# Rework of the start-up and V projection: engine split of the first weight unit, load order, PSUM bank choice and later waits before the first attention pair

A Trainium2 kernel in raw Bass, reviewed for correctness before it was run.

## The reference

~~~python
import math
import jax, jax.numpy as jnp
from jax import lax
import numpy as np
D_MODEL = 1024
BATCH = 1
SEQ = 512
DEPTH = 2
HEAD_DIM = 64
N_A_LAYERS = DEPTH // 2
N_B_LAYERS = DEPTH - N_A_LAYERS
FOX_HEADS = D_MODEL // HEAD_DIM
SWA_Q_HEADS = D_MODEL // HEAD_DIM
SWA_KV_HEADS = SWA_Q_HEADS // 8
SWA_GROUP = SWA_Q_HEADS // SWA_KV_HEADS
WINDOW = 128
Q_BLOCK = 128
D_FF = 4 * D_MODEL
N_BUCKETS = 32
REL_MAX_DIST = 128
NORM_EPS = 1e-6
kernel_name = "yoco_fox_swa_sink_hybrid"
def _rmsnorm(x, g):
    xf = x.astype(jnp.float32)
    y = xf * lax.rsqrt(jnp.mean(xf * xf, axis=-1, keepdims=True) + NORM_EPS)
    return (y * g.astype(jnp.float32)).astype(x.dtype)
def _t5_causal_bucket(dist):
    n = np.maximum(dist, 0)
    max_exact = N_BUCKETS // 2
    large = max_exact + (np.log(np.maximum(n, 1) / max_exact)
                         / np.log(REL_MAX_DIST / max_exact)
                         * (N_BUCKETS - max_exact)).astype(np.int32)
    large = np.minimum(large, N_BUCKETS - 1)
    return np.where(n < max_exact, n, large).astype(np.int32)
def _sq_relu_mlp(h, w_up, w_down):
    u = h @ w_up
    return (jnp.square(jax.nn.relu(u))) @ w_down
def _fox_attention(h, w_in, b_f, g_q, g_k, w_out):
    bsz, seq, _ = h.shape
    hw = FOX_HEADS * HEAD_DIM
    proj = h @ w_in
    q = _rmsnorm(proj[..., :hw].reshape(bsz, seq, FOX_HEADS, HEAD_DIM), g_q)
    k = _rmsnorm(proj[..., hw:2 * hw].reshape(bsz, seq, FOX_HEADS, HEAD_DIM), g_k)
    v = proj[..., 2 * hw:3 * hw].reshape(bsz, seq, FOX_HEADS, HEAD_DIM)
    log_f = jax.nn.log_sigmoid(proj[..., 3 * hw:].astype(jnp.float32)
                               + b_f.astype(jnp.float32))
    c = jnp.cumsum(log_f, axis=1).transpose(0, 2, 1)
    scale = HEAD_DIM ** -0.5
    outs = []
    for blk in range(seq // Q_BLOCK):
        t0, t1 = blk * Q_BLOCK, (blk + 1) * Q_BLOCK
        s = jnp.einsum('bqhd,bkhd->bhqk', q[:, t0:t1], k[:, :t1]).astype(jnp.float32) * scale
        s = s + c[:, :, t0:t1, None] - c[:, :, None, :t1]
        mask = np.arange(t1)[None, :] <= np.arange(t0, t1)[:, None]
        s = jnp.where(mask, s, -jnp.inf)
        p = jax.nn.softmax(s, axis=-1).astype(v.dtype)
        outs.append(jnp.einsum('bhqk,bkhd->bqhd', p, v[:, :t1]))
    o = jnp.concatenate(outs, axis=1).reshape(bsz, seq, hw)
    return o @ w_out
def _shared_kv(h, g_kv, w_kv, g_k):
    bsz, seq, _ = h.shape
    kvw = SWA_KV_HEADS * HEAD_DIM
    kv = _rmsnorm(h, g_kv) @ w_kv
    k = _rmsnorm(kv[..., :kvw].reshape(bsz, seq, SWA_KV_HEADS, HEAD_DIM), g_k)
    v = kv[..., kvw:].reshape(bsz, seq, SWA_KV_HEADS, HEAD_DIM)
    return k, v
def _band(x):
    bsz, seq = x.shape[:2]
    xb = x.reshape(bsz, seq // WINDOW, WINDOW, *x.shape[2:])
    prev = jnp.pad(xb[:, :-1], ((0, 0), (1, 0), (0, 0), (0, 0), (0, 0)))
    return jnp.concatenate([prev, xb], axis=2)
def _swa_sink_attention(h, w_q, g_q, k_band, v_band, sinks, rel_bias, w_out):
    bsz, seq, _ = h.shape
    nblk = seq // WINDOW
    q = _rmsnorm((h @ w_q).reshape(bsz, seq, SWA_Q_HEADS, HEAD_DIM), g_q)
    qb = q.reshape(bsz, nblk, WINDOW, SWA_KV_HEADS, SWA_GROUP, HEAD_DIM)
    s = jnp.einsum('bnqkgd,bnjkd->bnkgqj', qb, k_band).astype(jnp.float32) * (HEAD_DIM ** -0.5)
    dist = np.arange(WINDOW)[:, None] + WINDOW - np.arange(2 * WINDOW)[None, :]
    bias = rel_bias.astype(jnp.float32)[_t5_causal_bucket(dist)]
    bias = bias.transpose(2, 0, 1).reshape(SWA_KV_HEADS, SWA_GROUP, WINDOW, 2 * WINDOW)
    s = s + bias[None, None]
    valid = (dist >= 0) & (dist < WINDOW)
    blk_ok = (np.arange(nblk)[:, None] > 0) | (np.arange(2 * WINDOW)[None, :] >= WINDOW)
    mask = valid[None, :, :] & blk_ok[:, None, :]
    s = jnp.where(mask[None, :, None, None], s, -jnp.inf)
    sink = jnp.broadcast_to(
        sinks.astype(jnp.float32).reshape(1, 1, SWA_KV_HEADS, SWA_GROUP, 1, 1),
        s.shape[:-1] + (1,))
    p = jax.nn.softmax(jnp.concatenate([s, sink], axis=-1), axis=-1)[..., :-1]
    o = jnp.einsum('bnkgqj,bnjkd->bnqkgd', p.astype(v_band.dtype), v_band)
    return o.reshape(bsz, seq, SWA_Q_HEADS * HEAD_DIM) @ w_out
def setup_inputs(seed: int = 0) -> dict:
    key = jax.random.key(seed)
    ks = jax.random.split(key, 20)
    f32 = jnp.float32
    hw = FOX_HEADS * HEAD_DIM
    qw = SWA_Q_HEADS * HEAD_DIM
    kvw = SWA_KV_HEADS * HEAD_DIM
    def nrm(k, shape, fan_in):
        return jax.random.normal(k, shape, f32) * (fan_in ** -0.5)
    def gain(k, shape):
        return 1.0 + 0.05 * jax.random.normal(k, shape, f32)
    return {
        "x": jax.random.normal(ks[0], (BATCH, SEQ, D_MODEL), f32),
        "g_attn": gain(ks[1], (DEPTH, D_MODEL)),
        "g_mlp": gain(ks[2], (DEPTH, D_MODEL)),
        "w_in_a": nrm(ks[3], (N_A_LAYERS, D_MODEL, 3 * hw + FOX_HEADS), D_MODEL),
        "b_f": 3.0 + 0.5 * jax.random.normal(ks[4], (N_A_LAYERS, FOX_HEADS), f32),
        "gq_a": gain(ks[5], (N_A_LAYERS, HEAD_DIM)),
        "gk_a": gain(ks[6], (N_A_LAYERS, HEAD_DIM)),
        "w_out_a": nrm(ks[7], (N_A_LAYERS, hw, D_MODEL), hw),
        "g_kv": gain(ks[8], (D_MODEL,)),
        "w_kv": nrm(ks[9], (D_MODEL, 2 * kvw), D_MODEL),
        "gk_b": gain(ks[10], (HEAD_DIM,)),
        "w_q_b": nrm(ks[11], (N_B_LAYERS, D_MODEL, qw), D_MODEL),
        "gq_b": gain(ks[12], (N_B_LAYERS, HEAD_DIM)),
        "sinks": 0.5 * jax.random.normal(ks[13], (N_B_LAYERS, SWA_Q_HEADS), f32),
        "rel_bias": 0.2 * jax.random.normal(ks[14], (N_BUCKETS, SWA_Q_HEADS), f32),
        "w_out_b": nrm(ks[15], (N_B_LAYERS, qw, D_MODEL), qw),
        "w_up": nrm(ks[16], (DEPTH, D_MODEL, D_FF), D_MODEL),
        "w_down": nrm(ks[17], (DEPTH, D_FF, D_MODEL), D_FF),
    }
def reference(x, g_attn, g_mlp, w_in_a, b_f, gq_a, gk_a, w_out_a, g_kv, w_kv, gk_b,
              w_q_b, gq_b, sinks, rel_bias, w_out_b, w_up, w_down):
    h = x
    k_band = None
    v_band = None
    for layer in range(DEPTH):
        if layer < N_A_LAYERS:
            a = layer
            h = h + _fox_attention(_rmsnorm(h, g_attn[layer]), w_in_a[a], b_f[a],
                                   gq_a[a], gk_a[a], w_out_a[a])
        else:
            b = layer - N_A_LAYERS
            if b == 0:
                k_sh, v_sh = _shared_kv(h, g_kv, w_kv, gk_b)
                k_band, v_band = _band(k_sh), _band(v_sh)
            h = h + _swa_sink_attention(_rmsnorm(h, g_attn[layer]), w_q_b[b], gq_b[b],
                                        k_band, v_band, sinks[b], rel_bias, w_out_b[b])
        h = h + _sq_relu_mlp(_rmsnorm(h, g_mlp[layer]), w_up[layer], w_down[layer])
    return h
_drawn_inputs = setup_inputs
def setup_inputs(seed=0):
    import zlib
    import numpy as np
    out = dict(_drawn_inputs(seed))
    spreads = {}
    factors = {'gq_a': 3.57,
     'gk_a': 3.5,
     'g_kv': 5.081,
     'gk_b': 8.0,
     'gq_b': 8.0,
     'sinks': 64.0,
     'rel_bias': 3.375}
    for name, (base, spread) in spreads.items():
        noise = np.random.default_rng([zlib.crc32(name.encode()), seed]).standard_normal(out[name].shape)
        drawn = base * np.exp(spread * noise) if base else spread * noise
        out[name] = __import__('jax').numpy.asarray(drawn.astype(out[name].dtype))
    for name, factor in factors.items():
        out[name] = (out[name] * factor).astype(out[name].dtype)
    return out
~~~

## The kernel before

This version passed the check below.

Parts that the change does not touch are left out, as marked.

~~~python
from contextlib import ExitStack
import numpy as np
import concourse.bass as bass
from concourse import mybir
ALU = mybir.AluOpType
ACT = mybir.ActivationFunctionType
F32 = mybir.dt.float32
F32R = mybir.dt.float32r
AX_X = mybir.AxisListType.X
P = 128
D = 1024
T = 512
HD = 64
HEADS = 16
PAIRS = HEADS // 2
F = 4 * D
KC = D // P
TB = T // P
FH = F // 2 // P
WINDOW = 128
N_BUCKETS = 32
REL_MAX_DIST = 128
EPS = 1e-6
NEG = -1e30
UNIT = 2048
U_V = 0
U_PAIR = 4
U_OUT = [12, 53]
U_UP = [16, 32, 57, 73]
U_DOWN = [24, 40, 65, 81]
U_KV = 48
U_Q = 49
N_UNITS = 89
FILL_V, FILL_ATTN0, FILL_OUT_A, FILL_MLP0, FILL_KV, FILL_Q, FILL_OUT_B, FILL_MLP1 = range(8)
GAIN = {FILL_V: 0, FILL_ATTN0: 0, FILL_Q: 1, FILL_MLP0: 2, FILL_MLP1: 3, FILL_KV: 4}
C_IDENT, C_BLK, C_OND = 0, 128, 256
C_TEMP = 384
C_ANTI, C_ONES, C_MASKA, C_MASKT, C_HOT, C_NEG = 384, 512, 640, 768, 896, 1280
C_ALL = 1664
# ... lines 40 to 60 left out
def build(nc, x, g_attn, g_mlp, w_in_a, b_f, gq_a, gk_a, w_out_a, g_kv, w_kv, gk_b,
          w_q_b, gq_b, sinks, rel_bias, w_out_b, w_up, w_down, consts, out):
    with ExitStack() as ctx:
        base = nc.sbuf_base
        room = (nc.sbuf_bytes_remaining // 32) * 32
        ctx.enter_context(nc.sbuf_tensor("arena", [P, room // 4 - 8], F32))
# ... lines 67 to 75 left out
        def sem(name):
            return ctx.enter_context(nc.semaphore(name))
# ... lines 78 to 105 left out
        KB = 1024
# ... lines 107 to 152 left out
        ps = ctx.enter_context(nc.psum_tensor("ps", [P, 8, T], F32))
        ext = nc.dram_tensor("ext", [HEADS, 384], F32, kind="Internal").ap()
# ... lines 155 to 205 left out
        fox_v_ready = sem("fox_v_ready")
        ones_ready = sem("ones_ready")
        fox_max_scores_done = sem("fox_max_scores_done")
        fox_max_ready = sem("fox_max_ready")
# ... lines 210 to 247 left out
        r_made = sem("r_made")
        r_hi_ready = sem("r_hi_ready")
        r_lo_ready = sem("r_lo_ready")
        fin_ready = sem("fin_ready")
        fin_turned = sem("fin_turned")
        out_copied = sem("out_copied")
        out_stored = [sem("out_stored0"), sem("out_stored1")]
        def after(eng, s, count):
            if not (isinstance(count, int) and count <= 0):
                eng.wait_ge(s, count)
        SCORE_BANKS = ((2, 3, 4), (5, 6, 7))
        V_K = KC // 2
        V_BANKS = ((0, 1, 2, 3), (4, 5, 6, 0))
        Q_BANKS = (0, 4, 0, 0, 0, 0, 0, 0)
        block = ctx.enter_context(nc.Block())
        @block.sync
        def _(sp):
            def slot_free(u):
                after(sp, w_lo_ready, u - 1)
            def load(u, s, src, **shape):
                slot_free(u)
                dst = stage[:, s, :].rearrange("p (k n) -> p k n", **shape)
                sp.dma_start(dst, src).then_inc(landed[s], 16)
            sp.dma_start(kept[:], consts[:, 0:C_TEMP]).then_inc(consts_landed, 16)
            w_in = w_in_a[0].rearrange("(k p) n -> p k n", p=P)
            quarter_landed = v_quarter_landed + [landed[0]]
            for b in range(TB):
                sp.dma_start(x_in[:, b, :], x[0, b * P:(b + 1) * P, :]).then_inc(x_landed[b], 16)
            for k in range(V_K):
                sp.dma_start(stage[:, 0, k * T:(k + 1) * T], w_in[:, k, 2 * D:2 * D + T]).then_inc(quarter_landed[k], 16)
            for v in range(1, 4):
                if v == 2:
                    sp.dma_start(ctemp[:], consts[:, C_TEMP:C_ALL]).then_inc(ctemp_landed, 16)
                ch, kh = v // 2, v % 2
                load(U_V + v, (U_V + v) % 2, w_in[:, V_K * kh:V_K * kh + V_K, 2 * D + T * ch:2 * D + T * ch + T], k=V_K)
                if v == 1:
                    sp.dma_start(rel[0:N_BUCKETS, :], rel_bias).then_inc(small_landed, 16)
                    sp.dma_start(sinkb[:], sinks[0].partition_broadcast(P)).then_inc(small_landed, 16)
                    sp.dma_start(g_in2[0:16, :], g_mlp.rearrange("l (k p) -> (l k) p", p=P)).then_inc(small_landed, 16)
                    sp.dma_start(g_in2[16:24, :], g_kv.rearrange("(k p) -> k p", p=P)).then_inc(small_landed, 16)
                    for n, g in enumerate((gq_a[0], gk_a[0], gq_b[0], gk_b)):
                        sp.dma_start(g_in2[24 + n:25 + n, :].rearrange("o (t d) -> o t d", t=2),
                                     g[None, None, :].to_broadcast([1, 2, HD])).then_inc(small_landed, 16)
                    sp.wait_ge(wf_zero, 2)
                    sp.dma_start(bf[0:HEADS, :], b_f[0].rearrange("(h o) -> h o", o=1)).then_inc(wf_landed, 16)
                    sp.dma_start(wf[:, :, 0:HEADS], w_in[:, :, 3 * D:3 * D + HEADS]).then_inc(wf_landed, 16)
            def load_pair(i, s):
                slot_free(U_PAIR + i)
                dst = stage[:, s, :].rearrange("p (t k n) -> p t k n", t=2, k=KC)
                for t in range(2):
                    sp.dma_start(dst[:, t], w_in[:, :, bass.ds(i * P + t * D, P)]).then_inc(landed[s], 16)
            with sp.Fori(0, PAIRS // 2) as i:
                for j in range(2):
                    load_pair(2 * i + j, (U_PAIR + j) % 2)
            def load_out(which, w):
                src = w.rearrange("(k p) n -> p k n", p=P)
                with sp.Fori(0, 2) as i:
                    for j in range(2):
                        u = U_OUT[which] + j
                        load(u + 2 * i, u % 2, src[:, :, bass.ds(i * 512 + 256 * j, 256)], k=KC)
            def load_mlp(d):
                layer, half = d // 2, d % 2
                up = w_up[layer].rearrange("(k p) n -> p k n", p=P)
                with sp.Fori(0, 4) as i:
                    for j in range(2):
                        u = U_UP[d] + j
                        load(u + 2 * i, u % 2, up[:, :, bass.ds(i * 512 + 256 * j + half * (F // 2), 256)], k=KC)
                down = w_down[layer, half * (F // 2):(half + 1) * (F // 2), :].rearrange("(k p) n -> p k n", p=P)
                with sp.Fori(0, 4) as i:
                    for j in range(2):
                        u = U_DOWN[d] + j
                        load(u + 2 * i, u % 2, down[:, :, bass.ds(i * 256 + 128 * j, P)], k=FH)
            load_out(0, w_out_a[0])
            load_mlp(0)
            sp.wait_ge(xn_ready, KC * (FILL_OUT_A + 1))
            sp.wait_ge(bias_row_stored, 16)
            hank_src = bass.AP(ext.tensor, 0, [[1, P], [384, HEADS], [1, 2 * WINDOW]])
            sp.dma_start(hank[:], hank_src).then_inc(hank_landed, 16)
            load_mlp(1)
            load(U_KV, U_KV % 2, w_kv.rearrange("(k p) n -> p k n", p=P), k=KC)
# ... lines 328 to 334 left out
            for n in range(KC):
                sp.wait_ge(out_copied, n + 1)
                sp.dma_start(dst[:, :, n * P:(n + 1) * P], out_sb[:, n % 2]).then_inc(out_stored[n % 2], 16)
            for s in range(2):
                sp.wait_ge(out_stored[s], 16 * KC // 2)
        @block.gpsimd
        def _(pool):
            nc.gpsimd.memset(wf[:], 0.0).then_inc(wf_zero, 1)
            def low(u, s):
                pool.wait_ge(w_hi_ready, u + 1)
                for q in range(4):
                    c = slice(q * UNIT // 4, (q + 1) * UNIT // 4)
                    ins = nc.gpsimd.tensor_tensor(w_lo[:, s, c], stage[:, s, c], w_hi[:, s, c].bitcast(F32),
                                                  ALU.subtract)
                ins.then_inc(w_lo_ready, 1)
            def low_squares(lo, hi, t, ready, count, split):
                pool.wait_ge(ready, count)
                nc.gpsimd.tensor_tensor(lo[:], sqt[:, t, :], hi[:].bitcast(F32), ALU.subtract).then_inc(split, 1)
            def fox_squares(i, t):
                low_squares(fox_sq_lo, fox_sq_hi, t, fox_squared, 2 * i + t + 1, fox_squares_split)
            for k in range(V_K):
                if k < V_K - 1:
                    pool.wait_ge(v_quarter_hi, k + 1)
                else:
                    pool.wait_ge(w_hi_ready, U_V + 1)
                c = slice(k * T, (k + 1) * T)
                ins = nc.gpsimd.tensor_tensor(w_lo[:, 0, c], stage[:, 0, c], w_hi[:, 0, c].bitcast(F32), ALU.subtract)
            ins.then_inc(w_lo_ready, 1)
            low(U_V + 1, 1)
            with pool.Fori(1, U_PAIR // 2 + 1) as i:
                low(2 * i, 0)
                low(2 * i + 1, 1)
            def fox_step(i, s):
                fox_squares(i, 0)
                low(U_PAIR + i + 1, s)
                fox_squares(i, 1)
            fox_step(1, 0)
            with pool.Fori(1, PAIRS // 2) as t:
                fox_step(2 * t, 1)
                fox_step(2 * t + 1, 0)
            low(U_PAIR + PAIRS + 1, 1)
            with pool.Fori((U_PAIR + PAIRS + 2) // 2, (U_Q + 1) // 2) as i:
                low(2 * i, 0)
                low(2 * i + 1, 1)
            low(U_Q + 1, (U_Q + 1) % 2)
            pool.wait_ge(hankel_hi_ready, 1)
            for half in range(2):
                heads = slice(half * HEADS // 2, (half + 1) * HEADS // 2)
                nc.gpsimd.tensor_tensor(hk_lo[:, heads, :], hank[:, heads, :], hk_hi[:, heads, :].bitcast(F32),
                                        ALU.subtract).then_inc(hankel_lo_ready, 1)
                if half == 0:
                    low(U_Q + 2, (U_Q + 2) % 2)
            for j in range(PAIRS - 2):
# ... lines 388 to 393 left out
            assert (u + 1) % 2 == 0
            with pool.Fori((u + 1) // 2, N_UNITS // 2) as i:
                low(2 * i, 0)
                low(2 * i + 1, 1)
            low(N_UNITS - 1, 0)
        @block.scalar
        def _(act):
            def split(count, u, s):
                act.wait_ge(landed[s], 16 * count)
                after(act, w_used, u - 1)
                nc.scalar.activation(w_hi[:, s, :], stage[:, s, :], ACT.Copy).then_inc(w_hi_ready, 1)
            act.preload_act_table_set("natural_log_exp_and_others")
            act.dma_start(g_in[:], g_attn.rearrange("l (k p) -> (l k) p", p=P)).then_inc(gain_landed, 16)
            def norm_square(q, h_base, c, slot):
                act.wait_ge(h_written, h_base + c + 1)
                after(act, norm_accumulated, 9 * q + c if not (q == 0 and isinstance(c, int) and c < 2) else 0)
                src = hT[:, bass.ds(c, 1), :].rearrange("p a n -> p (a n)")
                nc.scalar.activation(sqt[:, slot, :], src, ACT.Square).then_inc(norm_squared, 1)
            def norm_rstd(q):
                act.wait_ge(norm_summed, q + 1)
                nc.scalar.activation(rst[:, 0, :], ps[:, 7, :], ACT.Ln, bias=EPS).then_inc(norm_ln_step, 1)
                act.wait_ge(norm_ln_step, 2 * q + 1)
                nc.scalar.activation(rst[:, 0, :], rst[:, 0, :], ACT.Exp, scale=-0.5).then_inc(norm_ln_step, 1)
                act.wait_ge(norm_ln_step, 2 * q + 2)
                nc.scalar.activation(sqt[:, 0, :], rst[:, 0, :], ACT.Square).then_inc(norm_rstd_ready, 1)
            def fill_hi():
                for c in range(KC):
                    act.wait_ge(xhat_ready, c + 1)
                    if c < V_K:
                        act.wait_ge(w_used, U_V + 3)
                    elif c < KC - 1:
                        act.wait_ge(v_chunk_used, c - V_K + 1)
                    else:
                        act.wait_ge(w_used, U_V + 4)
                    nc.scalar.activation(xn_hi[:, c, :], x_hat[:, c, :], ACT.Identity,
                                         scale=gains[:, c:c + 1]).then_inc(xn_hi_ready, 1)
            def h_hi(fill, h_base, c):
                act.wait_ge(h_written, h_base + c + 1)
                src = hT[:, bass.ds(c, 1), :].rearrange("p a n -> p (a n)")
                dst = xn_hi[:, bass.ds(c, 1), :].rearrange("p a n -> p (a n)")
                nc.scalar.activation(dst, src, ACT.Identity,
                                     scale=gains[:, bass.ds(8 * GAIN[fill] + c, 1)]).then_inc(xn_hi_ready, 1)
            def x_hi(c):
                h_hi(FILL_V, 0, c)
            act.wait_ge(constants_ready, 1)
            for k in range(V_K):
                x_hi(k)
                c = slice(k * T, (k + 1) * T)
                if k < V_K - 1:
                    act.wait_ge(v_quarter_landed[k], 16)
                    nc.scalar.activation(w_hi[:, 0, c], stage[:, 0, c], ACT.Copy).then_inc(v_quarter_hi, 1)
                else:
                    act.wait_ge(landed[0], 16)
                    nc.scalar.activation(w_hi[:, 0, c], stage[:, 0, c], ACT.Copy).then_inc(w_hi_ready, 1)
            for c in range(V_K, KC):
                x_hi(c)
            split(1, 1, 1)
            for c in range(KC):
                norm_square(0, 0, c, c % 2)
            split(2, 2, 0)
            norm_rstd(0)
            split(2, 3, 1)
            act.wait_ge(bias_row_ready, 1)
            act.dma_start(ext, ext_sb[:]).then_inc(bias_row_stored, 16)
            split(2 + 2, 4, 0)
            fill_hi()
            split(2 + 2, 5, 1)
            act.wait_ge(gate_projected, 1)
            act.wait_ge(bias_row_stored, 16)
# ... lines 463 to 469 left out
            def fox_square(i, t):
                if t == 0:
                    act.wait_ge(fox_q_projected, i + 1)
                else:
                    act.wait_ge(w_used, U_PAIR + i + 1)
                after(act, fox_normed, 2 * i - 1 + t)
                nc.scalar.activation(raw[:, t, :], ps[:, t, :], ACT.Copy)
                ins = nc.scalar.activation(sqt[:, t, :], ps[:, t, :], ACT.Square)
                if not (isinstance(i, int) and i == 0):
                    after(act, fox_summed, 2 * i + t)
                    ins = nc.scalar.activation(fox_sq_hi[:], ps[:, t, :], ACT.Square)
# ... lines 481 to 488 left out
            def fox_hi(i):
                act.wait_ge(fox_normed, 2 * i + 2)
                for e in range(2):
                    after(act, fox_scores_done, 2 * i - 1 + e)
                    own = slice(64 * e, 64 * e + 64)
                    nc.scalar.activation(qk_hi[own, :, e, :], qkn[own], ACT.Copy).then_inc(fox_hi_ready, 1)
            def fox_cross(i):
                for e in range(2):
                    own, other = slice(64 * e, 64 * e + 64), slice(64 - 64 * e, 128 - 64 * e)
                    nc.scalar.activation(qk_x[own, 0, e, :], qkn[own, 0, :], ACT.Copy)
                    nc.scalar.activation(qk_x[other, 1, e, :], qkn[own, 1, :], ACT.Copy).then_inc(fox_cross_ready, 1)
            def fox_exp(j, e):
                act.wait_ge(fox_scores_done, 2 * j + e + 1)
# ... lines 502 to 539 left out
            def out_hi(which, ready, c):
                act.wait_ge(ready, 2 * c + 2)
                nc.scalar.activation(o_hi[which][:, c, :], o_t[:, c, :], ACT.Copy).then_inc(xn_hi_ready, 1)
            fox_step(1, 2 + 4, 0)
            with act.Fori(1, 3) as t:
# ... lines 545 to 549 left out
            SLOT = 5
# ... lines 551 to 652 left out
            act.wait_ge(hank_landed, 16)
            nc.scalar.activation(hk_hi[:], hank[:], ACT.Copy).then_inc(hankel_hi_ready, 1)
            swa_square(1, q_raw[:, 0, :])
            act.wait_ge(swa_normed, 1)
# ... lines 657 to 687 left out
            for n in range(KC):
                if n + 2 < KC:
                    u = U_DOWN[3] + n + 2
                    split(u // 2 + SLOT, u, u % 2)
                if n >= 1:
                    turn_out = n - 1
                    act.wait_ge(fin_turned, turn_out + 1)
                    after(act, out_stored[turn_out % 2], 16 * (turn_out // 2))
                    nc.scalar.activation(out_sb[:, turn_out % 2], ps[:, 6 + turn_out % 2, :].rearrange(
                        "p (b n) -> p b n", b=TB), ACT.Copy).then_inc(out_copied, 1)
            act.wait_ge(fin_turned, KC)
            act.wait_ge(out_stored[1], 16 * (KC // 2 - 1))
            nc.scalar.activation(out_sb[:, 1], ps[:, 7, :].rearrange("p (b n) -> p b n", b=TB),
                                 ACT.Copy).then_inc(out_copied, 1)
        @block.vector
        def _(dve):
            V = nc.vector
# ... lines 705 to 724 left out
            def x_hat_chunk(c):
                V.scalar_tensor_tensor(out=x_hat[:, c, :], in0=hT[:, c, :], scalar=-0.5, in1=rst[:, 0, :],
                                       op0=ALU.mult, op1=ALU.mult).then_inc(xhat_ready, 1)
            def h_lo(fill, c):
                dve.wait_ge(xn_hi_ready, KC * fill + c + 1)
                one = [t[:, bass.ds(c, 1), :].rearrange("p a n -> p (a n)") for t in (hT, xn_hi, xn_lo)]
                V.scalar_tensor_tensor(out=one[2], in0=one[0], scalar=gains[:, bass.ds(8 * GAIN[fill] + c, 1)],
                                       in1=one[1].bitcast(F32), op0=ALU.mult, op1=ALU.subtract).then_inc(xn_ready, 1)
            def out_lo(which, fill, c):
                dve.wait_ge(xn_hi_ready, KC * fill + c + 1)
                V.tensor_tensor(o_lo[which][:, c, :], o_t[:, c, :], o_hi[which][:, c, :].bitcast(F32),
                                ALU.subtract).then_inc(xn_ready, 1)
            for c in range(KC):
                dve.wait_ge(x_turned, c + 1)
                V.tensor_copy(hT[:, c, :], ps[:, c, :]).then_inc(h_written, 1)
                if c >= 1:
                    h_lo(FILL_V, c - 1)
            h_lo(FILL_V, KC - 1)
            for c in range(KC):
                norm_add(0, c, c % 2)
            dve.wait_ge(bias_row_made, 1)
            V.tensor_tensor(ext_sb[:], ps[0:HEADS, 6, 0:384], ctemp[0:HEADS, C_NEG - C_TEMP:C_NEG - C_TEMP + 384],
                            ALU.add).then_inc(bias_row_ready, 1)
            norm_refine(0)
            for c in range(2):
                x_hat_chunk(c)
            dve.wait_ge(v_rstd_turned, 1)
            dve.wait_ge(gains_turned, 2)
            V.tensor_scalar(v_rst[:], ps[:, 7, 0:TB], -0.5, None, ALU.mult).then_inc(v_rstd_ready, 1)
            dve.wait_ge(v_rstd_ready, 1)
            def v_out(ch, b):
                dve.wait_ge(w_used, U_V + 2 * ch + 2)
                dst = v_all[:, 4 * ch:4 * ch + 4, b, :]
                src = ps[:, V_BANKS[ch][b], :].rearrange("p (a n) -> p a n", a=4)
                V.tensor_scalar(dst, src, v_rst[:, b:b + 1], None, ALU.mult).then_inc(v_stored, 1)
            for b in range(TB):
                v_out(0, b)
            for c in range(2, KC):
                x_hat_chunk(c)
            dve.wait_ge(gains_turned, 2)
            V.tensor_copy(gains[:, 16:44], ps[:, 7, 8:36]).then_inc(constants_ready, 1)
            dve.wait_ge(constants_ready, 2)
            for n, scale in enumerate((-0.5 * float(HD) ** -0.5, -0.5, 0.25 * float(HD) ** -0.5, 0.25)):
                V.tensor_scalar(half_gains[:, n:n + 1], gains[:, 40 + n:41 + n], scale, None, ALU.mult)
            V.tensor_scalar(nsink[:], sinkb[:], -1.0, None, ALU.mult).then_inc(constants_ready, 1)
            dve.wait_ge(wf_landed, 32)
            V.tensor_copy(wf_hi[:], wf[:]).then_inc(wf_split, 1)
            dve.wait_ge(wf_split, 1)
            V.tensor_tensor(wf_lo[:], wf[:], wf_hi[:].bitcast(F32), ALU.subtract).then_inc(wf_split, 1)
            dve.wait_ge(ctemp_landed, 16)
            for dst, src in ((ident_r, ident), (blk_r, blk), (anti_r, C_ANTI), (ones_r, C_ONES), (maskA_r, C_MASKA), (maskT_r, C_MASKT)):
                if isinstance(src, int):
                    src = ctemp[:, src - C_TEMP:src - C_TEMP + P]
                V.tensor_copy(dst[:], src)
            V.tensor_tensor(pick[:], ident[0:64, 0:HEADS], ident[0:64, 32:32 + HEADS], ALU.add)
            V.memset(vx[:, :, HD:2 * HD], 1.0).then_inc(ones_ready, 1)
            for c in range(KC):
                dve.wait_ge(xn_hi_ready, KC * FILL_ATTN0 + c + 1)
# ... lines 783 to 788 left out
            for e in range(2):
                rows = slice(64 - 64 * e, 128 - 64 * e)
                ins = V.tensor_copy(qk_hi[rows, 0, e, :].rearrange("p (b n) -> p b n", b=TB),
                                    ctemp[rows, None, C_ONES - C_TEMP:C_ONES - C_TEMP + P].to_broadcast([64, TB, P]))
            ins.then_inc(ones_ready, 1)
            dve.wait_ge(bias_row_stored, 16)
            V.memset(ct[:, 3, :], 1.0).then_inc(gate_vector_step, 1)
# ... lines 796 to 884 left out
            def add_chunk(bank, c):
                dst = hT[:, bass.ds(c, 1), :].rearrange("p a n -> p (a n)")
                V.tensor_tensor(dst, dst, ps[:, bank, :], ALU.add).then_inc(h_written, 1)
            def add_out(which, q, fill):
                acc_zero()
# ... lines 890 to 1029 left out
            for n in range(KC):
                dve.wait_ge(w_used, U_DOWN[3] + n + 1)
                after(dve, fin_turned, n - 1)
                V.tensor_tensor(qkn[:, n % 2, :], hT[:, n, :], ps[:, 4 + n % 2, :], ALU.add).then_inc(fin_ready, 1)
        @block.tensor
        def _(pe):
            mm = nc.tensor.matmul
            def three(out_, st_hi, st_lo, mv_hi, mv_lo, start, stop):
                mm(out_, st_hi, mv_hi, start=start, stop=False)
                mm(out_, st_hi, mv_lo, start=False, stop=False)
                return mm(out_, st_lo, mv_hi, start=False, stop=stop)
            pe.wait_ge(consts_landed, 16)
            pe.wait_ge(gain_landed, 16)
            nc.tensor.transpose(ps[:, 7, 0:16], g_in[:], ident[0:16, 0:16]).then_inc(gains_turned, 1)
            for b in range(TB):
                pe.wait_ge(x_landed[b], 16)
                for c in range(KC):
                    if b == 0 and c == KC - 1:
                        pe.wait_ge(constants_ready, 1)
                    ins = nc.tensor.transpose(ps[:, c, b * P:(b + 1) * P], x_in[:, b, c * P:(c + 1) * P], ident)
                    if b == TB - 1:
                        ins.then_inc(x_turned, 1)
            def norm_sum(q):
                pe.wait_ge(norm_accumulated, 9 * q + 9)
                mm(ps[:, 7, :], ones_d, acc, start=True, stop=True).then_inc(norm_summed, 1)
            def v_views(v):
                s = (U_V + v) % 2
                return [w[:, s, :].rearrange("p (k n) -> p k n", k=V_K) for w in (w_hi, w_lo)]
            blocks = [slice(b * P, (b + 1) * P) for b in range(TB)]
            wh, wl = v_views(0)
            for b in range(TB):
                pe.wait_ge(h_written, b + 1)
                for k in range(V_K):
                    if b == 0:
                        pe.wait_ge(xn_hi_ready, k + 1)
                        if k < V_K - 1:
                            pe.wait_ge(v_quarter_hi, k + 1)
                        else:
                            pe.wait_ge(w_hi_ready, U_V + 1)
                    mm(ps[:, V_BANKS[0][b], :], xn_hi[:, k, blocks[b]], wh[:, k, :], start=k == 0, stop=False)
                for k in range(V_K):
                    if b == 0:
                        pe.wait_ge(xn_ready, k + 1)
                    mm(ps[:, V_BANKS[0][b], :], xn_lo[:, k, blocks[b]], wh[:, k, :], start=False, stop=False)
            pe.wait_ge(w_lo_ready, U_V + 1)
            for b in range(TB):
                for k in range(V_K):
                    ins = mm(ps[:, V_BANKS[0][b], :], xn_hi[:, k, blocks[b]], wl[:, k, :], start=False, stop=False)
            ins.then_inc(w_used, 1)
            wh, wl = v_views(1)
            pe.wait_ge(w_lo_ready, U_V + 2)
            for b in range(TB):
                if b == 2:
                    pe.wait_ge(ctemp_landed, 16)
                    pe.wait_ge(small_landed, 16 * 8)
                    mm(ps[0:HEADS, 6, 0:384], rel[0:N_BUCKETS, :],
                       ctemp[0:N_BUCKETS, C_HOT - C_TEMP:C_HOT - C_TEMP + 384], start=True, stop=True).then_inc(bias_row_made, 1)
                for k in range(V_K):
                    if b == 3 and k == 2:
                        norm_sum(0)
                    if b == 0:
                        pe.wait_ge(xn_ready, V_K + k + 1)
                    ins = three(ps[:, V_BANKS[0][b], :], xn_hi[:, V_K + k, blocks[b]], xn_lo[:, V_K + k, blocks[b]],
                                wh[:, k, :], wl[:, k, :], False, k == V_K - 1)
            ins.then_inc(w_used, 1)
            wh, wl = v_views(2)
            pe.wait_ge(w_lo_ready, U_V + 3)
            for b in range(TB):
# ... lines 1098 to 1104 left out
                if b == 3:
                    pe.wait_ge(v_stored, 1)
                for k in range(V_K):
                    ins = three(ps[:, V_BANKS[1][b], :], xn_hi[:, k, blocks[b]], xn_lo[:, k, blocks[b]],
                                wh[:, k, :], wl[:, k, :], k == 0, False)
            ins.then_inc(w_used, 1)
            wh, wl = v_views(3)
            pe.wait_ge(w_lo_ready, U_V + 4)
            for k in range(V_K):
                for b in range(TB):
                    ins = three(ps[:, V_BANKS[1][b], :], xn_hi[:, V_K + k, blocks[b]], xn_lo[:, V_K + k, blocks[b]],
                                wh[:, k, :], wl[:, k, :], False, k == V_K - 1)
                ins.then_inc(v_chunk_used if k < V_K - 1 else w_used, 1)
            pe.wait_ge(wf_split, 2)
            pe.wait_ge(constants_ready, 3)
            for k in range(KC):
                pe.wait_ge(xn_ready, KC * FILL_ATTN0 + k + 1)
                ins = three(ps[:, 7, :], wf_hi[:, k, :], wf_lo[:, k, :], xn_hi[:, k, :], xn_lo[:, k, :],
                            k == 0, k == KC - 1)
            ins.then_inc(gate_projected, 1)
            pe.wait_ge(v_stored, 2 * TB)
            def proj_pair(i, s, t, sum_before=None):
                if t == 0:
                    pe.wait_ge(w_lo_ready, U_PAIR + i + 1)
                after(pe, fox_rstd_refined, 4 * i - 3 + 2 * t)
                wh = w_hi[:, s, :].rearrange("p (t k n) -> p t k n", t=2, k=KC)
                wl = w_lo[:, s, :].rearrange("p (t k n) -> p t k n", t=2, k=KC)
                for k in range(KC):
                    if k == 4 and sum_before is not None:
                        fox_sum(*sum_before)
                    ins = three(ps[:, t, :], wh[:, t, k], wl[:, t, k], xn_hi[:, k, :], xn_lo[:, k, :], k == 0, k == KC - 1)
                ins.then_inc(w_used if t else fox_q_projected, 1)
            def fox_sum(i, t):
                if isinstance(i, int) and i == 0:
                    pe.wait_ge(fox_squared, t + 1)
                    mm(ps[:, t, :], blk, sqt[:, t, :], start=True, stop=True).then_inc(fox_summed, 1)
                else:
                    pe.wait_ge(fox_squares_split, 2 * i + t - 1)
                    mm(ps[:, t, :], blk_r[:], fox_sq_hi[:], start=True, stop=False)
                    mm(ps[:, t, :], blk_r[:], fox_sq_lo[:], start=False, stop=True).then_inc(fox_summed, 1)
            def fox_max_scores(j):
# ... lines 1146 to 1164 left out
            def fox_scores(j):
                pe.wait_ge(fox_lo_ready, 2 * j + 2)
                pe.wait_ge(fox_cross_ready, 2 * j + 2)
                for e in range(2):
                    pe.wait_ge(fox_diag_ready, 2 * j + e + 1)
                    b0, b1, b2 = SCORE_BANKS[e]
                    for kb, bank, c0, start in ((0, b0, 0, True), (3, b1, 0, True), (1, b1, P, False), (2, b2, 0, True)):
                        n = (TB - kb) * P
                        o = ps[:, bank, c0:c0 + n]
                        ks, qs = slice(kb * P, (kb + 1) * P), slice(kb * P, T)
                        mm(o, qk_hi[:, 1, e, ks], qk_hi[:, 0, e, qs], start=start, stop=False)
                        mm(o, qk_x[:, 1, e, ks], qk_x[:, 0, e, qs], start=False, stop=False)
# ... lines 1177 to 1180 left out
                            mm(ps[:, bank, 0:2 * P].rearrange("p (a n) -> p a n", a=2), ident_r[:],
                               maskT_r[:, None, :].to_broadcast([P, 2, P]), start=False, stop=True)
                    ins.then_inc(fox_scores_done, 1)
            def fox_pv(j):
                pe.wait_ge(fox_v_ready, j + 1)
                for e in range(2):
                    pe.wait_ge(fox_probs_ready, 2 * j + e + 1)
                    for kb, src in ((0, 0), (1, 640), (2, 1024), (3, 512)):
                        n = (TB - kb) * P
                        ins = mm(ps[:, 4 + 3 * e, kb * P:T], vx[:, kb, HD * e:HD * e + P], pT[:, e, src:src + n],
                                 start=(kb == 0), stop=(kb == TB - 1))
                    ins.then_inc(fox_out_done, 1)
            pe.wait_ge(ones_ready, 2)
            proj_pair(0, 0, 0)
            proj_pair(0, 0, 1, (0, 0))
            def fox_step(i, s):
                proj_pair(i, s, 0, (0, 1) if isinstance(i, int) and i == 1 else None)
                fox_max_scores(i - 1)
                proj_pair(i, s, 1, (i, 0))
                fox_scores(i - 1)
                fox_sum(i, 1)
                fox_pv(i - 1)
            fox_step(1, 1)
            with pe.Fori(1, 4) as t:
                fox_step(2 * t, 0)
                fox_step(2 * t + 1, 1)
            def unit_d(u, s, banks, fill=None, k_waits=False, m=(xn_hi, xn_lo)):
                pe.wait_ge(w_lo_ready, u + 1)
                wh = w_hi[:, s, :].rearrange("p (k n) -> p k n", k=KC)
                wl = w_lo[:, s, :].rearrange("p (k n) -> p k n", k=KC)
                for k in range(KC):
# ... lines 1212 to 1217 left out
            def out_piece(which, j, halves, steps):
                u = U_OUT[which] + j
                fill = [FILL_OUT_A, FILL_OUT_B][which]
                wh = w_hi[:, u % 2, :].rearrange("p (k n) -> p k n", k=KC)
                wl = w_lo[:, u % 2, :].rearrange("p (k n) -> p k n", k=KC)
                for k in steps:
# ... lines 1224 to 1230 left out
            def proj_out_rest(which):
                h_base = [8, 32][which]
                u = U_OUT[which]
                for j in range(2, 4):
                    pe.wait_ge(h_written, h_base + 2 * (j - 1))
                    unit_d(u + j, (u + j) % 2, 2 * (j % 2), m=(o_hi[which], o_lo[which]))
            def mlp_up(d, fill, k_waits, q=None):
                u = U_UP[d]
                if q is not None:
                    pe.wait_ge(h_written, 14 if d == 0 else 38)
                unit_d(u, u % 2, 0, fill, k_waits)
                if q is not None:
                    norm_sum(q)
                    pe.wait_ge(h_written, 16 if d == 0 else 40)
                unit_d(u + 1, (u + 1) % 2, 2)
                with pe.Fori(1, 4) as t:
# ... lines 1247 to 1249 left out
            def down_unit(u, s, bank, d=None):
                pe.wait_ge(w_lo_ready, u + 1)
                wh = w_hi[:, s, :].rearrange("p (k n) -> p k n", k=FH)
                wl = w_lo[:, s, :].rearrange("p (k n) -> p k n", k=FH)
                for k in range(FH):
# ... lines 1255 to 1259 left out
            H_BASE = [16, 24, 40, 48]
            def mlp_down(d):
                u = U_DOWN[d]
                pe.wait_ge(h_written, H_BASE[d])
                down_unit(u, u % 2, 4, d)
                down_unit(u + 1, (u + 1) % 2, 5)
                with pe.Fori(1, 4) as t:
                    for j in range(2):
                        pe.wait_ge(h_written, H_BASE[d] + 2 * t + j - 1)
                        down_unit(u + j + 2 * t, (u + j) % 2, 4 + j)
            both = range(2)
# ... lines 1271 to 1289 left out
            for k in range(KC):
# ... lines 1291 to 1294 left out
                ins = three(ps[:, 2, :], wh[:, k, P:2 * P], wl[:, k, P:2 * P], xn_hi[:, k, :], xn_lo[:, k, :],
                            k == 0, k == KC - 1)
                ins.then_inc(kv_chunk_used if k < KC - 1 else w_used, 1)
            def swa_proj(i, k_waits=False, sum_before=None, ks=range(KC)):
                v, n = i // 2, i % 2
                u = U_Q + v
# ... lines 1301 to 1315 left out
                if ks[-1] == KC - 1:
                    ins.then_inc(w_used if n else swa_q_projected, 1)
            def swa_sum(m):
                pe.wait_ge(swa_squared, m + 1)
# ... lines 1320 to 1413 left out
            mlp_up(3, FILL_MLP1, False)
            pe.wait_ge(h_written, H_BASE[3])
            def turn_out(n):
                pe.wait_ge(fin_ready, n + 1)
# ... lines 1418 to 1427 left out
_INS = ["x", "g_attn", "g_mlp", "w_in_a", "b_f", "gq_a", "gk_a", "w_out_a", "g_kv", "w_kv", "gk_b",
        "w_q_b", "gq_b", "sinks", "rel_bias", "w_out_b", "w_up", "w_down"]
def kernel(**inputs):
# ... lines 1431 to 1436 left out
    for name in _INS + ["shape_consts"]:
        a = shape_constants() if name == "shape_consts" else _np.ascontiguousarray(inputs[name])
        arrays[f"in_{name}"] = a
        args.append(nc.dram_tensor(f"in_{name}", a.shape, _mybir.dt.from_np(a.dtype), kind="ExternalInput").ap())
    out = nc.dram_tensor("out", (1, T, D), _mybir.dt.float32, kind="ExternalOutput").ap()
# ... lines 1442 to 1445 left out
~~~

## The change

The change shortens the start of the kernel. The rounding of the first V weight unit moves from the scalar engine to gpsimd, so that the scalar engine only rounds x and can split the second unit sooner, and the constants load moves to the scalar engine's queue. The vector engine evacuates the transposed x in groups of four, and the tensor engine runs all hi×hi products of the first unit before the products that need the low part of x. The last V block goes to bank 2, so the first q/k projection can use banks 0 and 1 while the second V half is still being stored. The remaining waits move down to the first attention scores.

~~~diff
--- before.py
+++ after.py
@@ -256,9 +256,9 @@
             if not (isinstance(count, int) and count <= 0):
                 eng.wait_ge(s, count)
         SCORE_BANKS = ((2, 3, 4), (5, 6, 7))
         V_K = KC // 2
-        V_BANKS = ((0, 1, 2, 3), (4, 5, 6, 0))
+        V_BANKS = ((0, 1, 2, 3), (4, 5, 6, 2))
         Q_BANKS = (0, 4, 0, 0, 0, 0, 0, 0)
         block = ctx.enter_context(nc.Block())
         @block.sync
         def _(sp):
@@ -267,13 +267,13 @@
             def load(u, s, src, **shape):
                 slot_free(u)
                 dst = stage[:, s, :].rearrange("p (k n) -> p k n", **shape)
                 sp.dma_start(dst, src).then_inc(landed[s], 16)
-            sp.dma_start(kept[:], consts[:, 0:C_TEMP]).then_inc(consts_landed, 16)
             w_in = w_in_a[0].rearrange("(k p) n -> p k n", p=P)
             quarter_landed = v_quarter_landed + [landed[0]]
             for b in range(TB):
                 sp.dma_start(x_in[:, b, :], x[0, b * P:(b + 1) * P, :]).then_inc(x_landed[b], 16)
+            sp.wait_ge(x_landed[0], 16)
             for k in range(V_K):
                 sp.dma_start(stage[:, 0, k * T:(k + 1) * T], w_in[:, k, 2 * D:2 * D + T]).then_inc(quarter_landed[k], 16)
             for v in range(1, 4):
                 if v == 2:
@@ -352,8 +352,16 @@
                 nc.gpsimd.tensor_tensor(lo[:], sqt[:, t, :], hi[:].bitcast(F32), ALU.subtract).then_inc(split, 1)
             def fox_squares(i, t):
                 low_squares(fox_sq_lo, fox_sq_hi, t, fox_squared, 2 * i + t + 1, fox_squares_split)
             for k in range(V_K):
+                c = slice(k * T, (k + 1) * T)
+                if k < V_K - 1:
+                    pool.wait_ge(v_quarter_landed[k], 16)
+                    nc.gpsimd.tensor_copy(w_hi[:, 0, c], stage[:, 0, c]).then_inc(v_quarter_hi, 1)
+                else:
+                    pool.wait_ge(landed[0], 16)
+                    nc.gpsimd.tensor_copy(w_hi[:, 0, c], stage[:, 0, c]).then_inc(w_hi_ready, 1)
+            for k in range(V_K):
                 if k < V_K - 1:
                     pool.wait_ge(v_quarter_hi, k + 1)
                 else:
                     pool.wait_ge(w_hi_ready, U_V + 1)
@@ -402,8 +410,9 @@
                 act.wait_ge(landed[s], 16 * count)
                 after(act, w_used, u - 1)
                 nc.scalar.activation(w_hi[:, s, :], stage[:, s, :], ACT.Copy).then_inc(w_hi_ready, 1)
             act.preload_act_table_set("natural_log_exp_and_others")
+            act.dma_start(kept[:], consts[:, 0:C_TEMP]).then_inc(consts_landed, 16)
             act.dma_start(g_in[:], g_attn.rearrange("l (k p) -> (l k) p", p=P)).then_inc(gain_landed, 16)
             def norm_square(q, h_base, c, slot):
                 act.wait_ge(h_written, h_base + c + 1)
                 after(act, norm_accumulated, 9 * q + c if not (q == 0 and isinstance(c, int) and c < 2) else 0)
@@ -435,20 +444,13 @@
                                      scale=gains[:, bass.ds(8 * GAIN[fill] + c, 1)]).then_inc(xn_hi_ready, 1)
             def x_hi(c):
                 h_hi(FILL_V, 0, c)
             act.wait_ge(constants_ready, 1)
-            for k in range(V_K):
-                x_hi(k)
-                c = slice(k * T, (k + 1) * T)
-                if k < V_K - 1:
-                    act.wait_ge(v_quarter_landed[k], 16)
-                    nc.scalar.activation(w_hi[:, 0, c], stage[:, 0, c], ACT.Copy).then_inc(v_quarter_hi, 1)
-                else:
-                    act.wait_ge(landed[0], 16)
-                    nc.scalar.activation(w_hi[:, 0, c], stage[:, 0, c], ACT.Copy).then_inc(w_hi_ready, 1)
+            for c in range(V_K):
+                x_hi(c)
+            split(1, 1, 1)
             for c in range(V_K, KC):
                 x_hi(c)
-            split(1, 1, 1)
             for c in range(KC):
                 norm_square(0, 0, c, c % 2)
             split(2, 2, 0)
             norm_rstd(0)
@@ -733,14 +735,14 @@
             def out_lo(which, fill, c):
                 dve.wait_ge(xn_hi_ready, KC * fill + c + 1)
                 V.tensor_tensor(o_lo[which][:, c, :], o_t[:, c, :], o_hi[which][:, c, :].bitcast(F32),
                                 ALU.subtract).then_inc(xn_ready, 1)
-            for c in range(KC):
-                dve.wait_ge(x_turned, c + 1)
-                V.tensor_copy(hT[:, c, :], ps[:, c, :]).then_inc(h_written, 1)
-                if c >= 1:
-                    h_lo(FILL_V, c - 1)
-            h_lo(FILL_V, KC - 1)
+            for half in range(2):
+                for c in range(V_K * half, V_K * half + V_K):
+                    dve.wait_ge(x_turned, c + 1)
+                    V.tensor_copy(hT[:, c, :], ps[:, c, :]).then_inc(h_written, 1)
+                for c in range(V_K * half, V_K * half + V_K):
+                    h_lo(FILL_V, c)
             for c in range(KC):
                 norm_add(0, c, c % 2)
             dve.wait_ge(bias_row_made, 1)
             V.tensor_tensor(ext_sb[:], ps[0:HEADS, 6, 0:384], ctemp[0:HEADS, C_NEG - C_TEMP:C_NEG - C_TEMP + 384],
@@ -756,9 +758,9 @@
                 dve.wait_ge(w_used, U_V + 2 * ch + 2)
                 dst = v_all[:, 4 * ch:4 * ch + 4, b, :]
                 src = ps[:, V_BANKS[ch][b], :].rearrange("p (a n) -> p a n", a=4)
                 V.tensor_scalar(dst, src, v_rst[:, b:b + 1], None, ALU.mult).then_inc(v_stored, 1)
-            for b in range(TB):
+            for b in (2, 0, 1, 3):
                 v_out(0, b)
             for c in range(2, KC):
                 x_hat_chunk(c)
             dve.wait_ge(gains_turned, 2)
@@ -1066,8 +1068,9 @@
                             pe.wait_ge(v_quarter_hi, k + 1)
                         else:
                             pe.wait_ge(w_hi_ready, U_V + 1)
                     mm(ps[:, V_BANKS[0][b], :], xn_hi[:, k, blocks[b]], wh[:, k, :], start=k == 0, stop=False)
+            for b in range(TB):
                 for k in range(V_K):
                     if b == 0:
                         pe.wait_ge(xn_ready, k + 1)
                     mm(ps[:, V_BANKS[0][b], :], xn_lo[:, k, blocks[b]], wh[:, k, :], start=False, stop=False)
@@ -1121,17 +1124,17 @@
                 pe.wait_ge(xn_ready, KC * FILL_ATTN0 + k + 1)
                 ins = three(ps[:, 7, :], wf_hi[:, k, :], wf_lo[:, k, :], xn_hi[:, k, :], xn_lo[:, k, :],
                             k == 0, k == KC - 1)
             ins.then_inc(gate_projected, 1)
-            pe.wait_ge(v_stored, 2 * TB)
+            pe.wait_ge(v_stored, TB)
             def proj_pair(i, s, t, sum_before=None):
                 if t == 0:
                     pe.wait_ge(w_lo_ready, U_PAIR + i + 1)
                 after(pe, fox_rstd_refined, 4 * i - 3 + 2 * t)
                 wh = w_hi[:, s, :].rearrange("p (t k n) -> p t k n", t=2, k=KC)
                 wl = w_lo[:, s, :].rearrange("p (t k n) -> p t k n", t=2, k=KC)
                 for k in range(KC):
-                    if k == 4 and sum_before is not None:
+                    if sum_before is not None and k == (2 if isinstance(sum_before[0], int) and sum_before[0] == 0 else 4):
                         fox_sum(*sum_before)
                     ins = three(ps[:, t, :], wh[:, t, k], wl[:, t, k], xn_hi[:, k, :], xn_lo[:, k, :], k == 0, k == KC - 1)
                 ins.then_inc(w_used if t else fox_q_projected, 1)
             def fox_sum(i, t):
@@ -1189,13 +1192,15 @@
                         n = (TB - kb) * P
                         ins = mm(ps[:, 4 + 3 * e, kb * P:T], vx[:, kb, HD * e:HD * e + P], pT[:, e, src:src + n],
                                  start=(kb == 0), stop=(kb == TB - 1))
                     ins.then_inc(fox_out_done, 1)
-            pe.wait_ge(ones_ready, 2)
             proj_pair(0, 0, 0)
             proj_pair(0, 0, 1, (0, 0))
             def fox_step(i, s):
                 proj_pair(i, s, 0, (0, 1) if isinstance(i, int) and i == 1 else None)
+                if isinstance(i, int) and i == 1:
+                    pe.wait_ge(v_stored, 2 * TB)
+                    pe.wait_ge(ones_ready, 2)
                 fox_max_scores(i - 1)
                 proj_pair(i, s, 1, (i, 0))
                 fox_scores(i - 1)
                 fox_sum(i, 1)
~~~

## The check

The check is the build for the chip, then a run in the instruction-level simulator with its race detector on. The run must end, and the outputs must be finite and agree with the reference within bounds. The ways it can end:

A. it passes
B. a data race: two accesses to the same memory (SBUF, PSUM or DRAM) that nothing orders, a PSUM bank conflict among them
C. a semaphore race: a wait that different increments can meet, or an increment or clear that is not ordered with a wait and can change what the wait sees
D. deadlock or hang: instructions wait on each other for ever, whether the build finds the cycle, the simulator stops, or the run times out
E. NaN or inf turns up in an output or on the way
F. wrong values: finite, but they differ from the reference by more than the check allows
G. a read of memory that was never written or still holds another tile's data, or an access out of bounds
H. the build refuses the kernel: no space, an operand or instruction that the hardware rules do not allow, or a check of the builder such as low-precision accumulation
I. the chip stops the program with an error

## The review, before the run

**Weight-split semaphores (most doubtful).** Before the change, every increment of `w_hi_ready` came from the scalar queue, so the value n+1 meant that unit n had been rounded. Now gpsimd rounds unit 0 and ends with `nc.gpsimd.tensor_copy(w_hi[:, 0, c], stage[:, 0, c]).then_inc(w_hi_ready, 1)`. The scalar engine still runs `split(1, 1, 1)`, which also does `.then_inc(w_hi_ready, 1)`.

The question is whether anything orders these two increments.
- The scalar engine reaches `split(1, 1, 1)` after `constants_ready` 1 and four `x_hi` calls, which need `h_written` 1 to 4.
- `split` itself waits for `landed[1]` at 16. Its `after(act, w_used, u - 1)` has count 0 and emits nothing.
- `h_written` comes from the x transposes and does not depend on the weights.
- SP issues the unit 1 load without waiting on gpsimd, because `slot_free(1)` has count 0.

So no path leads from gpsimd's fourth quarter to the scalar increment.

Two waits use the threshold 1. The tensor engine has `pe.wait_ge(w_hi_ready, U_V + 1)` before its k = 3 matmul, and gpsimd has `pool.wait_ge(w_hi_ready, U_V + 1)` before its fourth subtraction. Either increment can take the semaphore from 0 to 1. If the scalar one comes first, both waits open while `w_hi[:, 0, 3*T:4*T]` may still be unwritten. `v_quarter_hi` covers only quarters 0 to 2.

In likely timing gpsimd wins. It copies 512 columns soon after quarter 3 lands, while unit 1 is a further 1 MiB load plus a 2048-column activation. Values would then be right, but the order is only luck, and a race detector should object to it. Thresholds of 2 and above are sound: unit 1 needs both increments, and `split(2, 2, 0)` waits for `w_used` 1.

**Staging and slot 0.** The unit 2 reload waits for `w_lo_ready` 1, which follows gpsimd's reads of slot 0. The scalar rewrite of `w_hi` slot 0 waits for `w_used` 1, and the tensor engine waited for `w_lo_ready` 1 before that. Safe.

**V banks.** Block 3 of the second half now writes bank 2 after `pe.wait_ge(v_stored, 1)`. The store order `(2, 0, 1, 3)` makes the first `v_stored` the read of bank 2. The two edits agree.

**Earlier q/k projection.** `pe.wait_ge(v_stored, TB)` means banks 0 to 3 of the first half have been read. Second-half results sit in 4, 5, 6 and 2, and `proj_pair(0, ...)` touches only 0 and 1. `fox_sum(0, t)` uses `blk` and `sqt`, not `blk_r`, so it does not need `ones_ready`. The waits for `v_stored` 8 and `ones_ready` 2 precede `fox_max_scores(0)` and the first use of `blk_r`. A hidden arena alias of `raw` with a buffer the vector engine still reads is a small residual risk.

**First V matmuls.** Each block opens its own bank with `start=k == 0`, after `h_written` b+1. The low products follow in a second loop and wait for `xn_ready`. The PSUM page of the Trainium skill says `first_mm` clears bits only within its own bank, so the four open groups do not disturb each other.

**Vector order and deadlock.** Copies 0–3 precede `h_lo` 0–3, then 4–7 likewise. The scalar engine finishes `x_hi` 0–3 before it blocks on `landed[1]`, whose load needs nothing from it. Counts of `h_written` and `xn_ready` still rise in chunk order. Taking `fox_sum` at k = 2 waits on `fox_squared`, which needs only projections already finished. No cycle found.

**Loads.** `consts_landed` still has one increment of 16 on its new queue. SP's wait on `x_landed[0]` has its producer issued earlier.

**Numerics and rules.** Gpsimd already writes the split's low halves, and the copy to `w_hi` is SBUF to SBUF. The order of accumulation within each bank does not change.

The place that deserves the least trust is `w_hi_ready` at value 1.

Chances: A 17%, B 6%, C 70%, D 2%, E 1%, F 2%, G 1%, H 1%, I 0%.

Forecast: C

## The result

The version failed with a semaphore race.

~~~text
SemaphoreRace: Activation (I-695) increments semaphore 114:w_hi_ready from 1 to 2 and is not ordered after Pool (I-496)'s wait for it >= 1, which can be met by Pool (I-488) (incremented it to 1) and also by this update: on hardware the wait may pass after either.
~~~

## The repair

A later version passed the same check. Against the failing version:

~~~diff
--- before.py
+++ after.py
@@ -348,31 +348,26 @@
                                                   ALU.subtract)
                 ins.then_inc(w_lo_ready, 1)
             def low_squares(lo, hi, t, ready, count, split):
                 pool.wait_ge(ready, count)
                 nc.gpsimd.tensor_tensor(lo[:], sqt[:, t, :], hi[:].bitcast(F32), ALU.subtract).then_inc(split, 1)
             def fox_squares(i, t):
                 low_squares(fox_sq_lo, fox_sq_hi, t, fox_squared, 2 * i + t + 1, fox_squares_split)
             for k in range(V_K):
                 c = slice(k * T, (k + 1) * T)
-                if k < V_K - 1:
-                    pool.wait_ge(v_quarter_landed[k], 16)
-                    nc.gpsimd.tensor_copy(w_hi[:, 0, c], stage[:, 0, c]).then_inc(v_quarter_hi, 1)
-                else:
-                    pool.wait_ge(landed[0], 16)
-                    nc.gpsimd.tensor_copy(w_hi[:, 0, c], stage[:, 0, c]).then_inc(w_hi_ready, 1)
+                pool.wait_ge(v_quarter_landed[k] if k < V_K - 1 else landed[0], 16)
+                nc.gpsimd.tensor_copy(w_hi[:, 0, c], stage[:, 0, c]).then_inc(v_quarter_hi, 1)
             for k in range(V_K):
-                if k < V_K - 1:
-                    pool.wait_ge(v_quarter_hi, k + 1)
-                else:
-                    pool.wait_ge(w_hi_ready, U_V + 1)
+                pool.wait_ge(v_quarter_hi, k + 1)
                 c = slice(k * T, (k + 1) * T)
                 ins = nc.gpsimd.tensor_tensor(w_lo[:, 0, c], stage[:, 0, c], w_hi[:, 0, c].bitcast(F32), ALU.subtract)
+                if k == 0:
+                    ins.then_inc(w_hi_ready, 1)
             ins.then_inc(w_lo_ready, 1)
             low(U_V + 1, 1)
             with pool.Fori(1, U_PAIR // 2 + 1) as i:
                 low(2 * i, 0)
                 low(2 * i + 1, 1)
             def fox_step(i, s):
                 fox_squares(i, 0)
                 low(U_PAIR + i + 1, s)
                 fox_squares(i, 1)
@@ -1058,22 +1053,19 @@
                 s = (U_V + v) % 2
                 return [w[:, s, :].rearrange("p (k n) -> p k n", k=V_K) for w in (w_hi, w_lo)]
             blocks = [slice(b * P, (b + 1) * P) for b in range(TB)]
             wh, wl = v_views(0)
             for b in range(TB):
                 pe.wait_ge(h_written, b + 1)
                 for k in range(V_K):
                     if b == 0:
                         pe.wait_ge(xn_hi_ready, k + 1)
-                        if k < V_K - 1:
-                            pe.wait_ge(v_quarter_hi, k + 1)
-                        else:
-                            pe.wait_ge(w_hi_ready, U_V + 1)
+                        pe.wait_ge(v_quarter_hi, k + 1)
                     mm(ps[:, V_BANKS[0][b], :], xn_hi[:, k, blocks[b]], wh[:, k, :], start=k == 0, stop=False)
             for b in range(TB):
                 for k in range(V_K):
                     if b == 0:
                         pe.wait_ge(xn_ready, k + 1)
                     mm(ps[:, V_BANKS[0][b], :], xn_lo[:, k, blocks[b]], wh[:, k, :], start=False, stop=False)
             pe.wait_ge(w_lo_ready, U_V + 1)
             for b in range(TB):
                 for k in range(V_K):
~~~

## Which parts matter

Each of these was run through the same check:

- only the part of the repair at lines 357 to 370 (from `if k < V_K - 1:`) of the failing version: failed with a semaphore race ("SemaphoreRace: Activation (I-695) increments semaphore 114:w_hi_ready from 1 to 2 and is not ordered after PE (I-3866)'s wait for it >= 1, which can be met by Pool (I-490) (incremented it to 1) and also by this update: on hardware the wait may pass after either.")
- only the part of the repair at lines 1067 to 1070 (from `if k < V_K - 1:`) of the failing version: failed with a semaphore race, as before

## Why

**The lines.** The change moves the rounding of the first V weight unit to gpsimd. Its last quarter ends with `nc.gpsimd.tensor_copy(w_hi[:, 0, c], stage[:, 0, c]).then_inc(w_hi_ready, 1)`. Unit 1 is still rounded on the scalar engine, by `split(1, 1, 1)`, which also increments `w_hi_ready`. Two waits use threshold 1: gpsimd's `pool.wait_ge(w_hi_ready, U_V + 1)` and the tensor engine's `pe.wait_ge(w_hi_ready, U_V + 1)`. Both mean "unit 0 is complete".

Before the change both increments came from the scalar queue, unit 0 first, so the value 1 could only mean unit 0. Now two engines make them.

**No order between them.** The scalar engine reaches `split(1, 1, 1)` after `constants_ready` and four `x_hi` calls, which depend on `h_written` and not on the weights. Inside `split` it waits for `landed[1]`; `after(act, w_used, u - 1)` has count 0 and emits nothing. The load of unit 1 is not held either, because `slot_free(1)` also has count 0. Nothing makes the scalar increment follow gpsimd's fourth copy or the waits for 1.

**The message.** In the simulated run Pool (I-488) moved the semaphore from 0 to 1 and Activation (I-695) moved it from 1 to 2. The detector objects that the second is not ordered after Pool (I-496)'s wait. If I-488 is the fourth copy and each wait or subtraction takes one number, the four wait-and-subtract steps run from 489 to 496, so I-496 is the fourth subtraction, which carries the wait. This fits I-490 as the first subtraction in the partial-repair run.

**The repair.** It gives the four quarters a semaphore that only gpsimd increments. All four copies now increment `v_quarter_hi`, and both consumers use `wait_ge(v_quarter_hi, k + 1)`. The value 4 then requires the fourth copy. `w_hi_ready` still needs one increment for unit 0, because later waits count units. It now sits on the first subtraction, under `if k == 0:`, and no visible wait for 1 remains. The next one, in `low(U_V + 1, 1)`, asks for 2 and so needs both engines' increments in whichever order. The scalar increment to 3 waits for `w_used` 1, which follows unit 0's `w_lo_ready`. This is a cure, not a silencing: the consumers now wait for the event they need.

**The partial runs.**
- The gpsimd part alone removes the complaint about Pool's wait. The same complaint then names PE (I-3866), with Pool (I-490) as the first increment: the tensor engine's wait for 1 was also exposed.
- The tensor-engine part alone still fails as before, since gpsimd's wait for 1 remains. By count it is also incomplete: that version raises `v_quarter_hi` only three times, so a wait for 4 could never be met. A hang there was not run; the race was reported.

Both parts are therefore needed.

**Not involved.** The bank change in `V_BANKS`, the store order `(2, 0, 1, 3)`, the moved `v_stored` and `ones_ready` waits, the regrouped vector loop, the earlier `fox_sum` and the load reordering stand unchanged in the version that passed.

**Not settled.** No run shows whether `w_hi_ready` could have stayed on the fourth copy once both waits for 1 were gone, or whether the order of the two increments ever reverses on a chip.

## On a chip

It could do harm. If the scalar increment came first, the tensor engine's wait would pass and the k = 3 matmuls could read a fourth quarter of `w_hi` not yet written, giving wrong V values with no error; this rests on the code. In the simulated run gpsimd came first, and no chip run is shown.

## The review in hindsight

The forecast was right, and the deciding step was asking whose increment could meet a wait for 1: "So no path leads from gpsimd's fourth quarter to the scalar increment." It checked the links in view (`h_written`, `landed[1]`, `w_used` with count 0, `slot_free(1)` with count 0) rather than relying on likely timing, and it named both waits. The tool reported gpsimd's wait first and the tensor engine's once that was repaired.

One statement leaves out a difference between the two readers. "If the scalar one comes first, both waits open while `w_hi[:, 0, 3*T:4*T]` may still be unwritten" treats the two readers alike. Gpsimd's wait stands after its own fourth copy and three subtractions in the same queue, so the tensor engine is the reader more plainly exposed. Queue order alone does not show that the fourth copy has completed, though: the kernel waits on `v_quarter_hi` even for gpsimd's own copies, and the detector objects to both waits.

The judgement that thresholds of 2 and above are sound agrees with the repaired version, which keeps one gpsimd increment on `w_hi_ready` and passes.

## What to carry to other kernels

When a producer step moves to another engine, list every increment of its semaphore and ask whether they still come from one queue in order. A threshold that once meant "unit n is done" loses that meaning when another engine can supply the same count without an ordering path. Give the moved step a semaphore that only its engine increments, and convert every consumer that waits for that step: each half of the repair here still failed when run alone. Check too that later waits on the old semaphore still reach their counts; here one gpsimd increment had to stay on `w_hi_ready`.
